# A change to a kernel

A Trainium2 kernel in raw Bass. Each change is traced through the code before it is run; then its result is given, and at the end why.

## The inputs

From the reference program:

~~~python
D_MODEL = 1024
BATCH = 1
SEQ = 128
DEPTH = 2
DEC_BATCH = 1
DEC_SEQ = 512
PAST_LEN = 128
GRID_W = 64
Q_BLOCK = 128
EPS = 1e-6
ROPE_THETA = 10000.0
N_MLA = (DEPTH + 1) // 2
N_GQA = DEPTH // 2
MLA_HEADS = 16
MLA_NOPE = 64
MLA_ROPE = 32
MLA_V = 64
Q_LORA = 384
KV_LORA = 256
KV_DIM = KV_LORA + MLA_ROPE
MLA_SCALE = 1.0 / math.sqrt(MLA_NOPE + MLA_ROPE)
GQA_HEADS = 16
GQA_KV_HEADS = 4
GQA_GROUP = GQA_HEADS // GQA_KV_HEADS
GQA_HEAD_DIM = 64
GQA_SCALE = 1.0 / math.sqrt(GQA_HEAD_DIM)
N_GROUPS = 4
EXPERTS_PER_GROUP = 4
N_EXPERTS = N_GROUPS * EXPERTS_PER_GROUP
TOP_K = 2
EXPERT_FF = 256
kernel_name = "hybrid_mla_gqa_hmoe_diffusion_step"
_drawn_inputs = setup_inputs
def setup_inputs(seed: int = 0) -> dict:
    key = jax.random.key(seed)
    ks = iter(jax.random.split(key, 40))
    f32 = jnp.float32
    D = D_MODEL
    def nrm(shape, scale):
        return scale * jax.random.normal(next(ks), shape, f32)
    def gain(shape):
        return 1.0 + 0.05 * jax.random.normal(next(ks), shape, f32)
    return {
        "x_prompt": nrm((BATCH, SEQ, D), 1.0),
        "x_sample": nrm((DEC_BATCH, DEC_SEQ, D), 1.0),
        "cache_mla": nrm((DEC_BATCH, N_MLA, PAST_LEN, KV_DIM), 1.0),
        "cache_gqa": nrm((DEC_BATCH, N_GQA, PAST_LEN, 2, GQA_KV_HEADS, GQA_HEAD_DIM), 1.0),
        "c": nrm((DEC_BATCH, D), 1.0),
        "c_ctx": nrm((D,), 1.0),
        "ada_w": nrm((DEPTH, D, 6 * D), 0.5 * D ** -0.5),
        "ada_b": nrm((DEPTH, 6 * D), 0.01),
        "norm_mix": gain((DEPTH, D)),
        "norm_ffn": gain((DEPTH, D)),
        "mla_w_dq": nrm((N_MLA, D, Q_LORA), D ** -0.5),
        "mla_q_norm": gain((N_MLA, Q_LORA)),
        "mla_w_uq": nrm((N_MLA, Q_LORA, MLA_HEADS * (MLA_NOPE + MLA_ROPE)), Q_LORA ** -0.5),
        "mla_w_dkv": nrm((N_MLA, D, KV_DIM), D ** -0.5),
        "mla_kv_norm": gain((N_MLA, KV_LORA)),
        "mla_w_uk": nrm((N_MLA, KV_LORA, MLA_HEADS, MLA_NOPE), KV_LORA ** -0.5),
        "mla_w_uv": nrm((N_MLA, KV_LORA, MLA_HEADS, MLA_V), KV_LORA ** -0.5),
        "mla_w_o": nrm((N_MLA, MLA_HEADS * MLA_V, D), (MLA_HEADS * MLA_V) ** -0.5),
        "gqa_w_qkv": nrm((N_GQA, D, (GQA_HEADS + 2 * GQA_KV_HEADS) * GQA_HEAD_DIM), D ** -0.5),
        "gqa_q_norm": gain((N_GQA, GQA_HEAD_DIM)),
        "gqa_k_norm": gain((N_GQA, GQA_HEAD_DIM)),
        "gqa_w_o": nrm((N_GQA, GQA_HEADS * GQA_HEAD_DIM, D), (GQA_HEADS * GQA_HEAD_DIM) ** -0.5),
        "moe_w_group": nrm((DEPTH, D, N_GROUPS), D ** -0.5),
        "moe_b_group": nrm((DEPTH, N_GROUPS), 0.01),
        "moe_w_expert": nrm((DEPTH, D, N_EXPERTS), D ** -0.5),
        "moe_b_expert": nrm((DEPTH, N_EXPERTS), 0.01),
        "moe_w_gate": nrm((DEPTH, N_EXPERTS, D, EXPERT_FF), D ** -0.5),
        "moe_w_up": nrm((DEPTH, N_EXPERTS, D, EXPERT_FF), D ** -0.5),
        "moe_w_down": nrm((DEPTH, N_EXPERTS, EXPERT_FF, D), EXPERT_FF ** -0.5),
        "final_norm": gain((D,)),
    }
def setup_inputs(seed=0):
    import zlib
    import numpy as np
    out = dict(_drawn_inputs(seed))
    spreads = {}
    factors = {'cache_mla': 4.451,
     'cache_gqa': 5.08,
     'ada_b': 3.662,
     'mla_q_norm': 8.0,
     'gqa_q_norm': 8.0,
     'moe_b_group': 5.744,
     'moe_b_expert': 8.0}
    for name, (base, spread) in spreads.items():
        noise = np.random.default_rng([zlib.crc32(name.encode()), seed]).standard_normal(out[name].shape)
        drawn = base * np.exp(spread * noise) if base else spread * noise
        out[name] = __import__('jax').numpy.asarray(drawn.astype(out[name].dtype))
    for name, factor in factors.items():
        out[name] = (out[name] * factor).astype(out[name].dtype)
    return out
~~~

## The kernel

This version passes the check below. Parts that the changes do not touch are left out, as marked.

~~~python
from contextlib import ExitStack
import numpy as np
import concourse.bass as bass
from concourse import mybir
F32 = mybir.dt.float32
I32 = mybir.dt.int32
ALU = mybir.AluOpType
ACT = mybir.ActivationFunctionType
AX = mybir.AxisListType
ds = bass.ds
P = 128
D = 1024
KD = D // P
NTILE = 5
# ... lines 15 to 25 left out
NG, EPG = 4, 4
NE = NG * EPG
NR = NG + NE
FF = 256
TOK = NTILE * P
PAIRS = 2 * TOK
SLOT_TILES = (PAIRS - NE) // P + NE
# ... lines 33 to 35 left out
NSLOT = 4
# ... lines 37 to 40 left out
ROUNDS = (SLOT_TILES - 2) // 2
LOOPED = 2 * ROUNDS
MASKED = -3.0e38
C_ID, C_ONE, C_TRI, C_CM = 0, P, 2 * P, 3 * P
C_SM = C_CM + LAT * ROPE
C_CG = C_SM + LAT * ROPE
C_SG = C_CG + LAT * HD
# ... lines 48 to 54 stand in the diff
    return ap.unsqueeze(1).broadcast_to([ap.shape[0], n, ap.shape[1]])
def blast(ap, n):
    return ap.unsqueeze(2).broadcast_to([ap.shape[0], ap.shape[1], n])
def split(ap, a):
    return ap.rearrange("p (a b) -> p a b", a=a)
A_HEADS = HEADS * KEYS + NKEYT * D + 3 * TOK
# ... lines 61 to 65 left out
R_M = R_FREE + NTILE * (NG + NE + NG + NE + 2 * EPG + 4 + NG + 2 * EPG + 2 * NE)
MATRICES = (("dq", "dkv", "uk", "uv", "uq0", "uq1", "wo0", "wo1"), ("qkv0", "qkv1", "qkv2", "gwo0", "gwo1"))
def program(nc, ctx, A, O):
    def sb(name, cols, dt=F32):
        return ctx.enter_context(nc.sbuf_tensor(name, [P, cols], dt))
    def split_rows(ap):
        return ap.rearrange("p (a b) -> p a b", b=P)
    sems = {}
    def S(name, layer=None):
        key = name if layer is None else f"{name}_{layer}"
        if key not in sems:
            sems[key] = ctx.enter_context(nc.semaphore(key))
        return sems[key]
    const = sb("const", C_END)
    X = sb("X", NTILE * D)
    vecb, colb = sb("vecb", P), sb("colb", VB_END)
    cond = sb("cond", 2 * KD)
    modc = sb("modc", 2 * 96)
    modt = sb("modt", P)
    mod_vec = sb("mod_vec", 4 * P)
    gate_rows = sb("gate_rows", 2 * D)
    zeros = sb("zeros", P)
    kvn_row, qkn_row = sb("kvn_row", KVL), sb("qkn_row", 2 * HD)
    rbias, rw = sb("rbias", 2 * NR), sb("rw", KD * NR)
    ring = sb("ring", NSLOT * SLOT)
    ssq, rstd, st = sb("ssq", NTILE), sb("rstd", NTILE), sb("st", 2 * NTILE)
    hst, hsum, hinv = sb("hst", HEADS), sb("hsum", HEADS), sb("hinv", HEADS)
# ... lines 93 to 101 stand in the diff
    def bank(b, n=BANK, at=0):
        return ps[:, b * BANK + at:b * BANK + at + n]
    def ar(at, n):
        return arena[:, at:at + n]
    def xt(t):
        return X[:, ds(t * D, D)]
# ... lines 108 to 119 left out
    e_xs, e_xsT = ar(14000, 2 * D), ar(16048, 2 * D)
    e_sil, e_hid, e_hidT, e_y = ar(18096, 2 * FF), ar(18608, 2 * FF), ar(19120, 2 * FF), ar(19632, 2 * D)
    e_g = ar(4 * D, 4 * D)
# ... lines 123 to 136 left out
    place, uses, order = {}, [0] * NSLOT, []
    def item(name):
        s = len(order) % NSLOT
        uses[s] += 1
        place[name] = (s, 32 * uses[s], len(order))
        order.append(name)
    def use_of(n):
        kind, l, t = order[n]
        if kind in ("gu", "dn"):
            return S("gu_done" if kind == "gu" else "y_done", l), t + 1
        if kind == "ada":
            return S("ada_made"), ADA_ITEMS * l + t + 1
        return S("ring_used"), sum(x[0] not in ("gu", "dn", "ada") for x in order[:n + 1])
    for l in range(2):
# ... lines 151 to 157 left out
        for n in range(-len(order) % NSLOT):
            item(("pad", l, n))
        item(("gu", l, 0))
        for t in range(SLOT_TILES):
            if t + 1 < SLOT_TILES:
                item(("gu", l, t + 1))
            item(("dn", l, t))
        for n in range(-len(order) % NSLOT):
            item(("pad", 2 + l, n))
    def slot_of(name, cols):
        s = place[name][0]
        return ring[:, s * SLOT:s * SLOT + cols]
# ... lines 170 to 175 stand in the diff
        eng.drain().then_inc(S("phase_over"), 1)
        eng.wait_ge(S("phase_over"), 4 * (n + 1))
    rows_of = {"dq": A["mla_w_dq"][0], "dkv": A["mla_w_dkv"][0], "uk": A["mla_w_uk"], "uv": A["mla_w_uv"],
               "uq": A["mla_w_uq"][0], "wo": A["mla_w_o"][0], "qkv": A["gqa_w_qkv"][0], "gwo": A["gqa_w_o"][0]}
    cols_of = {"dq": (QL, 0), "dkv": (KV, 0), "uk": (D, 0), "uv": (D, 0), "uq0": (768, 0), "uq1": (768, 768)}
    for n in (*MATRICES[0], *MATRICES[1]):
        cols_of.setdefault(n, (BANK, BANK * int(n[-1]) if n[-1].isdigit() else 0))
    inputs = [(const[:], A["const"]), (mod_vec[0:MODS, :], A["vec_m"]), (vecb[0:VB_END, :], A["vec_b"]),
              (X[:, 0:D], A["x_prompt"][0]), (split(X[:, D:], LAT), A["x_sample"][0].rearrange("(t p) n -> p t n", p=P)),
              (m_key[:, 0:KV], A["cache_mla"][0, 0]),
              (kvn_row[:], A["mla_kv_norm"][0:1, :].broadcast_to([P, KVL])),
              (qkn_row[:, 0:HD], A["gqa_q_norm"][0:1, :].broadcast_to([P, HD])),
              (qkn_row[:, HD:2 * HD], A["gqa_k_norm"][0:1, :].broadcast_to([P, HD]))]
    for l in range(2):
        inputs.append((rbias[:, l * NR:l * NR + NG], A["moe_b_group"][l:l + 1, :].broadcast_to([P, NG])))
        inputs.append((rbias[:, l * NR + NG:(l + 1) * NR], A["moe_b_expert"][l:l + 1, :].broadcast_to([P, NE])))
    block = ctx.enter_context(nc.Block())
# ... lines 193 to 200 stand in the diff
            kk = src.shape[0] // P
            w = split(ring[:, s * SLOT:s * SLOT + kk * cols], kk)
            src = src.rearrange("(k p) n -> p k n", p=P)
            ha = (kk + 1) // 2
            sp.dma_start(w[:, 0:ha], src[:, 0:ha, off:off + cols]).then_inc(S(f"ring_landed{s}"), 16)
            sp.dma_start(w[:, ha:kk], src[:, ha:kk, off:off + cols]).then_inc(S(f"ring_landed{s}"), 16)
        def load_gu(l, t, e):
            s = place[("gu", l, t)][0]
            w = split(ring[:, s * SLOT:(s + 1) * SLOT], KD)
            for m, name in enumerate(("moe_w_gate", "moe_w_up")):
                src = A[name][l][ds(e, 1)].rearrange("e (k p) n -> p (e k) n", p=P)
                sp.dma_start(w[:, :, m * FF:(m + 1) * FF], src).then_inc(S(f"ring_landed{s}"), 16)
        def load_dn(l, t, e):
            s = place[("dn", l, t)][0]
            w = split(ring[:, s * SLOT:s * SLOT + 2 * D], 2)
            src = A["moe_w_down"][l][ds(e, 1)].rearrange("e (k p) n -> p (e k) n", p=P)
            for k in range(2):
                sp.dma_start(w[:, k:k + 1], src[:, k:k + 1]).then_inc(S(f"ring_landed{s}"), 16)
# ... lines 219 to 225 stand in the diff
            for name in order:
                if name[0] == "pad" and name[1] == l:
                    s, _, n = place[name]
                    free(n)
                    sp.nop().then_inc(S(f"ring_landed{s}"), 32)
        for l in range(2):
            for n in range(ADA_ITEMS) if l == 0 else range(ADA_SPLIT[1], ADA_ITEMS):
                load(("ada", l, n), A["ada_w"][l], BANK, n * BANK)
            for n in MATRICES[l]:
                load((n, l, 0), rows_of[n.rstrip("012")], *cols_of[n])
            if l == 0:
# ... lines 237 to 243 stand in the diff
            e = expert_of(0)
# ... lines 245 to 251 stand in the diff
                load_gu(l, u + 1, e_next)
# ... lines 253 to 270 stand in the diff
            dst = O[0][0] if t == 0 else O[1][0, (t - 1) * P:t * P, :]
            sp.dma_start(dst, e_h[:, t * D:(t + 1) * D]).then_inc(S("results_stored"), 16)
        sp.wait_ge(S("results_stored"), 16 * NTILE)
    @block.gpsimd
    def _(pool):
        pool.memset(zeros[:], 0.0).then_inc(S("zero_made"), 1)
# ... lines 277 to 283 stand in the diff
        nc.gpsimd.tensor_copy(split(m_kT[64:96, :], HEADS), bmid(m_krT[64:96, :], HEADS)).then_inc(S("rope_keys"), 1)
        for l in range(2):
            meet(pool, 2 * l)
            pool.wait_ge(S("routed", l), 1)
# ... lines 288 to 304 stand in the diff
    @block.scalar
    def _(act):
        for dst, src in inputs:
            act.dma_start(dst, src).then_inc(S("inputs"), 16)
        act.wait_ge(S("cols_ready"), 1)
        act.activation(cond[:], colb[:, VB_COND:VB_COND + 2 * KD], ACT.Silu).then_inc(S("cond_ready"), 1)
# ... lines 311 to 351 left out
        def experts(l):
# ... lines 353 to 358 left out
            act.dma_start(split(rw[:], KD)[:, :, 0:NG], A["moe_w_group"][l].rearrange("(k p) n -> p k n", p=P))\
                .then_inc(S("router_landed", l), 16)
            act.dma_start(split(rw[:], KD)[:, :, NG:NR], A["moe_w_expert"][l].rearrange("(k p) n -> p k n", p=P))\
# ... lines 362 to 368 left out
            if l == 0:
                mod_out(1, 0, ADA_SPLIT[0])
            act.wait_ge(S("shifted", l), 1)
            act.activation(r_ex, r_sh, ACT.Exp).then_inc(S("r_exp", l), 1)
            if l == 0:
                mod_out(1, *ADA_SPLIT)
# ... lines 375 to 399 stand in the diff
        def turned_m(t):
            j = t if t > 0 else 5 if t == 0 else 0
            act.wait_ge(S("turned", 0), t + 2)
            if t >= 0:
                for m in range(3):
                    act.activation(m_qlT[:, m * TOK + t * P:m * TOK + (t + 1) * P], bank(4, P, m * P), ACT.Identity,
# ... lines 406 to 432 left out
        def ql(it):
            act.activation(split(qls, 3), split(m_qlT, 3)[:, :, ds(it * P, P)], ACT.Copy).then_inc(S("ql_ready"), 1)
# ... lines 435 to 444 left out
        with act.Fori(0, LAT - 1) as i:
# ... lines 446 to 486 left out
        def q_stage_g(it):
            act.activation(split(qT[:, 0:D], 8), split(g_qT, 8)[:, :, ds(it * P, P)], ACT.Copy).then_inc(S("q_ready", 1), 1)
# ... lines 489 to 492 left out
        with act.Fori(0, LAT - 1) as i:
# ... lines 494 to 502 left out
    def _(dve):
# ... lines 504 to 507 left out
        def modulation(l):
            dve.wait_ge(S("mod_landed", l), 16)
            m = modt[0:MODS, :]
            nc.vector.tensor_tensor(m, m, mod_vec[0:MODS, l * P:(l + 1) * P], ALU.add)
            settle()
            nc.vector.scalar_tensor_tensor(m, m, const[0:MODS, C_SEL:C_SEL + 1], mod_vec[0:MODS, (2 + l) * P:(3 + l) * P],
                                           ALU.add, ALU.mult).then_inc(S("mod_ready", l), 1)
# ... lines 515 to 517 left out
        def row_stats(name):
            dve.wait_ge(S(f"{name}_squared"), NTILE)
            nc.vector.tensor_scalar(st[:, 0:NTILE], ssq[:], 1.0 / D, EPS, ALU.mult, ALU.add).then_inc(S(f"{name}_mean"), 1)
# ... lines 521 to 523 left out
        def norm(l, t):
            if t >= 2:
                dve.wait_ge(S("n_turned", l), t - 1)
            nc.vector.tensor_scalar(xn[l](t), xt(t), rstd[:, t:t + 1], None, ALU.mult).then_inc(S("xn_ready", l), 1)
        def mod_cols(l, t):
# ... lines 529 to 532 left out
            for k in range(KD):
                at = 96 * l + 48 * v + k
                last = nc.vector.tensor_scalar(hT[l](t)[:, k * P:(k + 1) * P], ps[:, k * P:(k + 1) * P],
                                               modc[:, at + 8:at + 9], modc[:, at:at + 1], ALU.mult, ALU.add)
            last.then_inc(S("hT_ready", l), 1)
        def rope(out0, out1, cs, sn):
            nc.vector.tensor_tensor(out0, cs[..., 0], sn[..., 1], ALU.subtract)
            return nc.vector.tensor_tensor(out1, sn[..., 0], cs[..., 1], ALU.add)
        def residual(l, it, kind):
            dve.wait_ge(S("mixed"), tiles_before(l, it) + 1)
            mix = ps[:, 6 * BANK:8 * BANK]
            nc.vector.tensor_tensor(mix, mix, gate_rows[:, kind * D:(kind + 1) * D], ALU.mult)
            settle()
            nc.vector.tensor_tensor(xt(it), xt(it), mix, ALU.add).then_inc(S("mix_out"), 1)
        def heads(l, it, keys, last_mix=None):
            past = tiles_before(l, it)
            for h in range(HEADS + 2):
                if h == 2 and last_mix:
                    last_mix()
                if h < HEADS:
                    dve.wait_ge(S("scored"), past * HEADS + h + 1)
                    nc.vector.tensor_reduce(hst[:, h:h + 1], scores(h, keys), AX.XY, ALU.max, negate=True)\
                        .then_inc(S("max_ready"), 1)
                if 0 <= h - 1 < HEADS:
# ... lines 557 to 560 left out
                    nc.vector.tensor_scalar(pbuf(j, keys), pbuf(j, keys), hinv[:, j:j + 1], None, ALU.mult)\
# ... lines 562 to 571 left out
        def post_m(t):
            dve.wait_ge(S("proj_squared", 0), t + 1)
            nc.vector.tensor_scalar(pst[:, 2:3], pst[:, 0:1], 1.0 / QL, EPS, ALU.mult, ALU.add)
            nc.vector.tensor_scalar(pst[:, 3:4], pst[:, 1:2], 1.0 / KVL, EPS, ALU.mult, ALU.add).then_inc(S("proj_mean", 0), 1)
# ... lines 576 to 582 left out
            nc.vector.tensor_scalar(m_ql[:, (t % 2) * QL:(t % 2 + 1) * QL], bank(2, QL), pst[:, 6:7], None, ALU.mult)
            nc.vector.scalar_tensor_tensor(key[:, 0:KVL], bank(3, KVL), pst[:, 7:8], kvn_row[:], ALU.mult, ALU.mult)
# ... lines 585 to 587 left out
            else:
                cs, sn = m_rope[:, 0:ROPE], m_rope[:, ROPE:2 * ROPE]
                at = (t - 1) * ROPE
                nc.vector.tensor_tensor(cs, pe_, const[:, C_CM + at:C_CM + at + ROPE], ALU.mult)
                nc.vector.tensor_tensor(sn, pe_, const[:, C_SM + at:C_SM + at + ROPE], ALU.mult)
# ... lines 593 to 596 left out
        def post_g(t):
# ... lines 598 to 601 left out
            nc.vector.tensor_tensor(g_a, qk, qk, ALU.mult)
            settle()
            nc.vector.tensor_reduce(pst[:, 0:20], split(g_a, heads_), AX.X, ALU.add)
            settle()
            nc.vector.tensor_scalar(pst[:, 20:40], pst[:, 0:20], 1.0 / HD, EPS, ALU.mult, ALU.add).then_inc(S("proj_mean", 1), 1)
# ... lines 607 to 609 left out
            nc.vector.tensor_tensor(split(qk, heads_), split(qk, heads_), blast(pst[:, 0:20], HD), ALU.mult)
            settle()
            nc.vector.tensor_tensor(split(qk[:, 0:NQ], HEADS), split(qk[:, 0:NQ], HEADS), bmid(qkn_row[:, 0:HD], HEADS), ALU.mult)
            last = nc.vector.tensor_tensor(split(qk[:, NQ:W], KVH), split(qk[:, NQ:W], KVH), bmid(qkn_row[:, HD:2 * HD], KVH),
                                           ALU.mult)
            if t > 0:
                at = (t - 1) * HD
                settle()
                nc.vector.tensor_tensor(split(g_a, heads_), split(qk, heads_), bmid(const[:, C_CG + at:C_CG + at + HD], heads_), ALU.mult)
                nc.vector.tensor_tensor(split(g_b, heads_), split(qk, heads_), bmid(const[:, C_SG + at:C_SG + at + HD], heads_), ALU.mult)
# ... lines 620 to 644 left out
        def q_stage(it):
            if not isinstance(it, int) or it:
                dve.wait_ge(S("q_out"), it + 1)
                pe_ = split(q_tok, HEADS)[:, :, NOPE:QD]
                cos = const[:, ds(it * ROPE + (C_CM - ROPE), ROPE)]
                sin = const[:, ds(it * ROPE + (C_SM - ROPE), ROPE)]
                nc.vector.tensor_tensor(split(q_cos, HEADS), pe_, bmid(cos, HEADS), ALU.mult)
                nc.vector.tensor_tensor(split(q_sin, HEADS), pe_, bmid(sin, HEADS), ALU.mult)
# ... lines 653 to 659 left out
        def attend(l, stage):
# ... lines 661 to 664 left out
            with dve.Fori(1, LAT) as i:
# ... lines 666 to 670 left out
        def routing(l):
            r4 = const[:, C_R4:C_R4 + NG]
            n = [R_FREE]
            def new(cols):
                n[0] += cols
                return e_r[:, n[0] - cols:n[0]]
# ... lines 677 to 679 left out
            T5 = NTILE
            lg, le = new(T5 * NG), new(T5 * NE)
            sc4, t80, ein, e2 = new(T5 * NG), new(T5 * NE), new(T5 * EPG), new(T5 * EPG)
            gm, m1, m2, mx = new(T5), new(T5), new(T5), new(T5)
            og, o1, o2 = new(T5 * NG), new(T5 * EPG), new(T5 * EPG)
            M1, M2, M = new(T5 * NE), new(T5 * NE), new(T5 * NE)
# ... lines 686 to 693 stand in the diff
            lo = split(bank(2, T5 * 32), T5)
            nc.vector.tensor_tensor(split(lg, T5), lo[:, :, 0:NG], bmid(rbias[:, l * NR:l * NR + NG], T5), ALU.add)
            op(nc.vector.tensor_tensor(split(le, T5), lo[:, :, NG:NR], bmid(rbias[:, l * NR + NG:(l + 1) * NR], T5), ALU.add))
            def first_max(oh, v, m):
                op(nc.vector.tensor_reduce(m, split(v, T5), AX.X, ALU.max))
                op(nc.vector.tensor_tensor(split(sc4, T5), split(v, T5), blast(m, NG), ALU.is_equal))
                op(nc.vector.tensor_tensor(split(sc4, T5), split(sc4, T5), bmid(r4, T5), ALU.mult))
                op(nc.vector.tensor_reduce(mx, split(sc4, T5), AX.X, ALU.max))
                op(nc.vector.tensor_tensor(split(oh, T5), split(sc4, T5), blast(mx, NG), ALU.is_equal))
            first_max(og, lg, gm)
            nc.vector.tensor_tensor(split(sh[:, 0:T5 * NG], T5), split(lg, T5), blast(gm, NG), ALU.subtract)
            op(nc.vector.tensor_tensor(t80.rearrange("p (x j) -> p x j", j=EPG), le.rearrange("p (x j) -> p x j", j=EPG),
                                       blast(og, EPG), ALU.mult))
            op(nc.vector.tensor_reduce(split(ein, T5), t80.rearrange("p (t g j) -> p t j g", t=T5, g=NG), AX.X, ALU.add))
            first_max(o1, ein, m1)
            op(nc.vector.scalar_tensor_tensor(e2, o1, MASKED, ein, ALU.mult, ALU.add))
            first_max(o2, e2, m2)
            nc.vector.tensor_tensor(sh[:, T5 * NG:], m2, m1, ALU.subtract).then_inc(S("shifted", l), 1)
            for oh, m in ((o1, M1), (o2, M2)):
                for g in range(NG):
                    nc.vector.tensor_tensor(m.rearrange("p (t g j) -> p t g j", t=T5, g=NG)[:, :, g], split(oh, T5),
                                            blast(split(og, T5)[:, :, g], EPG), ALU.mult)
            settle()
            nc.vector.tensor_tensor(M, M1, M2, ALU.add).then_inc(S("picked", l), 1)
            dve.wait_ge(S("ranked", l), 1)
            op(nc.vector.tensor_copy(rank, bank(3, T5 * NE)))
            nc.vector.tensor_copy(cnt, bank(3, NE, T5 * NE))
            for t in range(1, T5):
                settle()
                nc.vector.tensor_tensor(rank[:, t * NE:(t + 1) * NE], rank[:, t * NE:(t + 1) * NE], cnt, ALU.add)
                settle()
                nc.vector.tensor_tensor(cnt, cnt, bank(3, NE, (T5 + t) * NE), ALU.add)
            settle()
            op(nc.vector.tensor_scalar(nt, cnt, 0.0, None, ALU.is_gt))
            for k in range(1, NTILE):
                op(nc.vector.scalar_tensor_tensor(nt, cnt, float(k * P), nt, ALU.is_gt, ALU.add))
            src = nt
            for k, dst in ((1, cs), (2, c2), (4, cs), (8, c2)):
                nc.vector.tensor_copy(dst[:, 0:k], src[:, 0:k])
                op(nc.vector.tensor_tensor(dst[:, k:NE], src[:, k:NE], src[:, 0:NE - k], ALU.add))
                src = dst
# ... lines 735 to 751 stand in the diff
            op(nc.vector.scalar_tensor_tensor(den, ex[:, T5 * NG:], 1.0, den, ALU.add, ALU.mult))
            op(nc.vector.reciprocal(w_pair[:, 0:T5], den))
            op(nc.vector.tensor_tensor(w_pair[:, T5:], w_pair[:, 0:T5], ex[:, T5 * NG:], ALU.mult))
        w_pair = e_r[:, R_W:R_W + 2 * NTILE]
        def experts(l):
            row_stats(f"ffn{l}")
            dve.wait_ge(S("rows_e", l), 16 * 6)
            for t in range(NTILE):
                v = 0 if t == 0 else 1
                h = e_h[:, t * D:(t + 1) * D]
                nc.vector.scalar_tensor_tensor(h, xt(t), rstd[:, t:t + 1], e_row[:, 2 * v * D:(2 * v + 1) * D], ALU.mult, ALU.mult)
                settle()
                nc.vector.tensor_tensor(h, h, e_row[:, (2 * v + 1) * D:(2 * v + 2) * D], ALU.add).then_inc(S("h_ready", l), 1)
            routing(l)
            def xsT(t, u):
                dve.wait_ge(S("xs_used", l), t + 1)
                nc.vector.tensor_copy(e_xsT[:, (u % 2) * D:(u % 2 + 1) * D], ps[:, 0:D]).then_inc(S("xsT_ready", l), 1)
            def hid(t, u):
                dve.wait_ge(S("sil_ready", l), t + 1)
                c = slice((u % 2) * FF, (u % 2 + 1) * FF)
                nc.vector.tensor_tensor(e_hid[:, c], bank(2 + u % 2, FF, FF), e_sil[:, c], ALU.mult).then_inc(S("hid_ready", l), 1)
            def hidT(t, u):
                dve.wait_ge(S("hid_turned", l), t + 1)
                nc.vector.tensor_copy(e_hidT[:, (u % 2) * FF:(u % 2 + 1) * FF], bank(4, FF)).then_inc(S("hidT_ready", l), 1)
# ... lines 776 to 792 stand in the diff
                v = 0 if t == 0 else 1
                nc.vector.tensor_scalar(a, a, w_pair[:, t:t + 1], None, ALU.mult)
                settle()
                nc.vector.scalar_tensor_tensor(a, b, w_pair[:, NTILE + t:NTILE + t + 1], a, ALU.mult, ALU.add)
                settle()
                nc.vector.tensor_tensor(a, a, gate_rows[:, v * D:(v + 1) * D], ALU.mult)
                settle()
                nc.vector.tensor_tensor(xt(t), xt(t), a, ALU.add).then_inc(S("combined", l), 1)
# ... lines 801 to 812 left out
        for t in range(NTILE):
            nc.vector.scalar_tensor_tensor(e_h[:, t * D:(t + 1) * D], xt(t), rstd[:, t:t + 1], e_row[:, 0:D], ALU.mult, ALU.mult)\
                .then_inc(S("y_ready"), 1)
    @block.tensor
    def _(pe):
        mm = nc.tensor.matmul
        def turn(out, in_, rows=P):
            return nc.tensor.transpose(out, in_, ident[0:rows, 0:rows])
        pe.wait_ge(S("inputs"), 16 * len(inputs))
        turn(bank(7, VB_END), vecb[0:VB_END, :], VB_END).then_inc(S("cols_turned"), 1)
        def ada(l, a, b):
            c = cond[:].rearrange("p (v k) -> p k v", v=2)
            for n in range(a, b):
# ... lines 826 to 828 left out
                w = split(slot_of(("ada", l, n), SLOT), KD)
                for k in range(KD):
                    last = mm(bank(4 + n % 2)[0:2, :], c[:, k], w[:, k], start=k == 0, stop=k == KD - 1)
                last.then_inc(S("ada_made"), 1)
        def turn_mods(l):
            pe.wait_ge(S("mod_ready", l), 1)
            turn(bank(6, MODS), modt[0:MODS, :], MODS).then_inc(S("mod_turned", l), 1)
        def turn_tile(l, t):
# ... lines 837 to 839 left out
            for k in range(KD):
                last = turn(ps[:, k * P:(k + 1) * P], xn[l](t)[:, k * P:(k + 1) * P])
            last.then_inc(S("n_turned", l), 1)
        def project(l, t, parts, out_sem):
# ... lines 844 to 846 left out
            for b, (name, cols) in enumerate(parts):
                if t == 0:
                    wait_landed(pe, (name, l, 0))
                w = split(slot_of((name, l, 0), KD * cols), KD)
                for k in range(KD):
                    last = mm(bank(2 + b, cols), hT[l](t)[:, k * P:(k + 1) * P], w[:, k], start=k == 0, stop=k == KD - 1)
            last.then_inc(S("projected", l), 1)
        def mix(l, it, half):
            name = (MATRICES[l][-2 + half], l, 0)
            w = split(slot_of(name, SLOT), KD)
            for k in range(KD):
                last = mm(bank(6 + half), oT[:, k * P:(k + 1) * P], w[:, k], start=k == 0, stop=k == KD - 1)
            if half:
                last.then_inc(S("mixed"), 1)
        def heads(l, it, keys, score_of, v_of, last_mix=None):
# ... lines 862 to 865 left out
            for n in range(HEADS + 3):
# ... lines 867 to 876 left out
                if 0 <= n - 2 < HEADS:
# ... lines 878 to 881 left out
                    for j in range(keys // P):
                        last = turn(ps[:, 4 * BANK + j * P:4 * BANK + (j + 1) * P], pbuf(h, keys)[:, j * P:(j + 1) * P])
# ... lines 884 to 893 left out
        def attend(l, make_q, turn_q, score_of, v_of):
            def tile(it, keys, last, more):
                heads(l, it, keys, score_of, v_of, last)
                if more:
# ... lines 898 to 900 left out
                if more:
# ... lines 902 to 908 left out
            with pe.Fori(1, LAT - 1) as i:
# ... lines 910 to 917 left out
        def turn_keys_m(t):
            j = t if t > 0 else 5 if t == 0 else 0
            if t >= 0:
                pe.wait_ge(S("proj_out", 0), t + 1)
                pe.wait_ge(S("turned_out", 0), t + 1)
                for m in range(3):
                    turn(bank(4, P, m * P), m_ql[:, (t % 2) * QL + m * P:(t % 2) * QL + (m + 1) * P])
            key = m_key[:, j * KV:(j + 1) * KV]
            for m in range(2):
                turn(bank(5, P, m * P), key[:, m * P:(m + 1) * P])
            turn(ps[0:ROPE, 5 * BANK + 2 * P:5 * BANK + 3 * P], key[:, KVL:KV]).then_inc(S("turned", 0), 1)
        def turn_keys_g(t):
            W = NQ + NK
            if t >= 0:
                pe.wait_ge(S("qk_ready"), t + 1)
                pe.wait_ge(S("turned_out", 1), t + 1)
                for m in range(8):
                    turn(ps[:, 5 * BANK + m * P:5 * BANK + (m + 1) * P], g_qk[:, (t % 2) * W + m * P:(t % 2) * W + (m + 1) * P])
# ... lines 936 to 939 left out
            for h in range(KVH):
                last = turn(ps[0:HD, 7 * BANK + h * P:7 * BANK + (h + 1) * P], k[:, h * HD:(h + 1) * HD])
# ... lines 942 to 995 left out
        def turn_q(it):
# ... lines 997 to 999 left out
            for h in range(HEADS):
                last = turn(ps[0:QD, h * P:(h + 1) * P], q_tok[:, h * QD:(h + 1) * QD])
# ... lines 1002 to 1007 left out
        def pads(l):
            n = sum(x[0] == "pad" and x[1] == l for x in order)
            if n:
                used(n)
        def experts(l):
            def turn_h(t):
# ... lines 1014 to 1016 left out
                for k in range(KD):
                    last = turn(ps[:, k * P:(k + 1) * P], e_h[:, t * D + k * P:t * D + (k + 1) * P])
# ... lines 1019 to 1021 left out
            for t in range(NTILE):
# ... lines 1023 to 1025 left out
                for k in range(KD):
                    last = mm(bank(2, NR, t * 32), e_hT[:, (t % 2) * D + k * P:(t % 2) * D + (k + 1) * P], rw[:, k * NR:(k + 1) * NR],
                              start=k == 0, stop=k == KD - 1)
                last.then_inc(S("logits", l), 1)
            if l == 0:
                ada(1, 0, ADA_SPLIT[0])
            pe.wait_ge(S("picked", l), 1)
            M = e_r[:, R_M:R_M + NTILE * NE]
            mm(bank(3, NTILE * NE), tri, M, start=True, stop=True)
            mm(bank(3, NTILE * NE, NTILE * NE), ones, M, start=True, stop=True).then_inc(S("ranked", l), 1)
# ... lines 1036 to 1042 stand in the diff
                    last = turn(ps[:, k * P:(k + 1) * P], e_xs[:, (u % 2) * D + k * P:(u % 2) * D + (k + 1) * P])
                last.then_inc(S("xs_used", l), 1)
            def gate_up(t, u, more=0):
                pe.wait_ge(S("xsT_ready", l), t + 1)
                wait_landed(pe, ("gu", l, u), more)
                w = split(slot_of(("gu", l, u), SLOT), KD)
                for k in range(KD):
                    last = mm(bank(2 + u % 2), e_xsT[:, (u % 2) * D + k * P:(u % 2) * D + (k + 1) * P], w[:, k],
                              start=k == 0, stop=k == KD - 1)
                last.then_inc(S("gu_done", l), 1)
            def turn_hid(t, u):
                pe.wait_ge(S("hid_ready", l), t + 1)
                for k in range(2):
                    last = turn(bank(4, P, k * P), e_hid[:, (u % 2) * FF + k * P:(u % 2) * FF + (k + 1) * P])
                last.then_inc(S("hid_turned", l), 1)
            def down(t, u, more=0):
                pe.wait_ge(S("hidT_ready", l), t + 1)
                pe.wait_ge(S("y_out", l), t + 1)
                wait_landed(pe, ("dn", l, u), more)
                w = split(slot_of(("dn", l, u), 2 * D), 2)
                for n in range(2):
                    for k in range(2):
                        last = mm(bank(6 + n), e_hidT[:, (u % 2) * FF + k * P:(u % 2) * FF + (k + 1) * P],
                                  w[:, k, n * BANK:(n + 1) * BANK], start=k == 0, stop=k == 1)
                last.then_inc(S("y_done", l), 1)
            turn_rows(0, 0, 0)
# ... lines 1069 to 1086 stand in the diff
        turn_mods(1)
        meet(pe, 1)
        projection(1, (("qkv0", BANK), ("qkv1", BANK), ("qkv2", BANK)), turn_keys_g, S("qk_ready"))
        pe.wait_ge(S("turned_out", 1), NKEYT)
        def score_g(h):
            half = slice(64 * (h % 2), 64 * (h % 2) + 64)
# ... lines 1093 to 1101 left out
def constants():
    c = np.zeros((P, C_END), np.float32)
    c[:, C_ID:C_ID + P] = np.eye(P)
    c[:, C_ONE:C_ONE + P] = 1.0
    c[:, C_TRI:C_TRI + P] = np.triu(np.ones((P, P)), 1)
    t = np.arange(LAT * P)
    row, col = (t // GRID_W).astype(np.float32), (t % GRID_W).astype(np.float32)
    for dim, at_c, at_s in ((ROPE, C_CM, C_SM), (HD, C_CG, C_SG)):
        axis = dim // 2
        inv = np.power(np.float32(10000.0), -np.arange(0, axis, 2, dtype=np.float32) / np.float32(axis)).astype(np.float32)
        ang = np.concatenate([row[:, None] * inv, col[:, None] * inv], axis=1)
        for f, at in ((np.cos, at_c), (np.sin, at_s)):
            v = np.repeat(f(ang).astype(np.float32), 2, axis=1).reshape(LAT, P, dim)
# ... lines 1115 to 1120 stand in the diff
    import concourse.bacc as bacc
    from concourse.bass_utils import run_bass_kernel_spmd
    a = {n: np.ascontiguousarray(np.asarray(x)) for n, x in inputs.items()}
    small = ("c", "c_ctx", "ada_b", "norm_mix", "norm_ffn", "mla_q_norm")
    lay = {n: x for n, x in a.items() if n not in small}
    one = np.ones((KD, P), np.float32)
    bias = [np.concatenate([a["ada_b"][l].reshape(-1, P)] * 2) for l in range(2)]
    gain = [np.concatenate([one, a["norm_mix"][l].reshape(KD, P), one, one, a["norm_ffn"][l].reshape(KD, P), one] * 2)
            for l in range(2)]
    lay["vec_m"] = np.ascontiguousarray(np.concatenate(bias + gain, axis=1))
    lay["vec_b"] = np.concatenate([a["c_ctx"].reshape(-1, P), a["c"].reshape(-1, P), a["mla_q_norm"].reshape(-1, P)])
    lay["mla_w_uk"] = a["mla_w_uk"].reshape(KVL, HEADS * NOPE)
    lay["mla_w_uv"] = a["mla_w_uv"].reshape(KVL, HEADS * VD)
    lay["const"] = constants()
    nc = bacc.Bacc("TRN2", target_bir_lowering=False, num_devices=1)
    A = {n: nc.dram_tensor(f"in_{n}", x.shape, mybir.dt.from_np(x.dtype), kind="ExternalInput").ap() for n, x in lay.items()}
    shapes = ((1, P, D), (1, LAT * P, D), (1, 1, P, KV), (1, 1, P, 2, KVH, HD))
    O = [nc.dram_tensor(f"out_{i}", s, F32, kind="ExternalOutput").ap() for i, s in enumerate(shapes)]
# ... lines 1139 to 1142 left out
~~~

## The check

Each version is built for the chip and then run in the instruction-level simulator with its race detector on. The run must end, and the outputs must be finite and agree with the reference within bounds. A version can fail by a data race, a semaphore race, a deadlock, NaN or inf, wrong values, a read of memory that it has not written, or a refusal by the build. The simulator fills memory that was never written with NaN and refuses most reads of bytes that still belong to an earlier tile.

## Change 1, to the kernel above

~~~diff
--- before.py
+++ after.py
@@ -48,7 +48,8 @@
 C_R4 = C_SG + LAT * HD
 C_TI = C_R4 + NG
 C_SEL = C_TI + SLOT_TILES
-C_END = C_SEL + 1
+C_RND = C_SEL + 1
+C_END = C_RND + ROUNDS
 MODS = 2 * 6 * KD
 VB_COND, VB_QN, VB_END = 0, 16, 19
 def bmid(ap, n):
@@ -93,9 +94,9 @@
     pst = sb("pst", 3 * (HEADS + KVH))
     arena = sb("arena", ARENA)
     expert, slot_i = sb("expert", SLOT_TILES, I32), sb("slot_i", 2 * NTILE, I32)
+    rounds = sb("rounds", 2, I32)
     ps = ctx.enter_context(nc.psum_tensor("ps", [P, 8 * BANK], F32))
-    hs = nc.dram_tensor("slot_rows", (SLOT_TILES * P, D), F32).ap()
-    ys = nc.dram_tensor("slot_out", (SLOT_TILES * P, D), F32).ap()
+    slots = nc.dram_tensor("slot_rows", (SLOT_TILES * P, D), F32).ap()
     modraw = [nc.dram_tensor(f"mod_raw{l}", (2, 6 * D), F32).ap() for l in range(2)]
     modrow = [nc.dram_tensor(f"mod_rows{l}", (2, 6, D), F32).ap() for l in range(2)]
     ident, ones, tri = const[:, C_ID:C_ID + P], const[:, C_ONE:C_ONE + P], const[:, C_TRI:C_TRI + P]
@@ -170,6 +171,9 @@
     def wait_landed(pe, name, more=0):
         s, v, _ = place[name]
         pe.wait_ge(S(f"ring_landed{s}"), more + v)
+    def rounds_needed(eng, l):
+        eng.wait_ge(S("routed", l), 1)
+        return eng.value_load(rounds[0:1, 0:1], min_val=1, max_val=ROUNDS)
     def tiles_before(l, it):
         return it + NTILE * l
     def meet(eng, n):
@@ -193,8 +197,17 @@
     @block.sync
     def _(sp):
         def free(n):
-            if n >= NSLOT:
+            if n >= NSLOT and not (order[n - NSLOT][0] in ("gu", "dn") and order[n][0] not in ("gu", "dn")):
                 sp.wait_ge(*use_of(n - NSLOT))
+        def fill_slots(l, R):
+            last = place[("dn", l, SLOT_TILES - 1)][2]
+            for n in range(last - NSLOT + 1, last + 1):
+                kind, _, t = order[n]
+                sp.wait_ge(S("gu_done" if kind == "gu" else "y_done", l), R * 2 + (t - LOOPED + 1))
+                sp.nop().then_inc(S("slots_used"), 1)
+                with sp.Fori(0, ROUNDS) as i:
+                    with sp.If(i >= R):
+                        sp.nop().then_inc(S(f"ring_landed{n % NSLOT}"), 32)
         def load(name, src, cols, off):
             s, _, n = place[name]
             free(n)
@@ -219,7 +232,7 @@
         def load_rows(l, t, u, used=None):
             if used is not None:
                 sp.wait_ge(S("xs_used", l), used)
-            sp.dma_start(e_xs[:, (u % 2) * D:(u % 2 + 1) * D], hs[ds(t * P, P), :]).then_inc(S(f"xs_landed{u % 2}", l), 16)
+            sp.dma_start(e_xs[:, (u % 2) * D:(u % 2 + 1) * D], slots[ds(t * P, P), :]).then_inc(S(f"xs_landed{u % 2}", l), 16)
         def expert_of(t):
             return sp.value_load(expert[0:1, ds(t, 1)], min_val=0, max_val=NE - 1)
         def pads(l):
@@ -237,7 +250,7 @@
                 for n in range(ADA_SPLIT[1]):
                     load(("ada", 1, n), A["ada_w"][1], BANK, n * BANK)
             pads(l)
-            sp.wait_ge(S("routed", l), 1)
+            R = rounds_needed(sp, l)
             sp.wait_ge(S("rows_scattered", l), 16 * 2 * NTILE)
             load_rows(l, 0, 0)
             load_rows(l, 1, 1)
@@ -245,7 +258,7 @@
             if l == 0:
                 sp.wait_ge(S("ada_made"), ADA_ITEMS + ADA_SPLIT[1])
             load_gu(l, 0, e)
-            def turn(t, u):
+            def turn(t, u, before=None):
                 e, e_next = expert_of(t), expert_of(t + 1)
                 if u:
                     sp.wait_ge(S("gu_done", l), t)
@@ -253,18 +266,21 @@
                 if u + 2 < SLOT_TILES:
                     load_rows(l, t + 2, u, t + 1)
                 if u >= 2:
-                    sp.wait_ge(S("y_done", l), t - 1)
+                    sp.wait_ge(S("y_done", l), t - 1 if before is None else before)
                 load_dn(l, u, e)
             for t in range(2):
                 turn(t, t)
             with sp.Fori(1, ROUNDS) as i:
-                for u in range(2):
-                    turn(i * 2 + u, u + 2)
+                with sp.If(i < R):
+                    for u in range(2):
+                        turn(i * 2 + u, u + 2)
+            before = sp.value_load(rounds[0:1, 1:2], min_val=1, max_val=LOOPED - 1)
             for t in range(LOOPED, SLOT_TILES - 1):
-                turn(t, t)
-            e = expert_of(SLOT_TILES - 1)
-            sp.wait_ge(S("y_done", l), SLOT_TILES - 2)
+                turn(R * 2 + (t - LOOPED), t, before if t == LOOPED else R * 2 + (t - LOOPED - 1))
+            e = expert_of(R * 2 + (SLOT_TILES - 1 - LOOPED))
+            sp.wait_ge(S("y_done", l), R * 2 + (SLOT_TILES - 2 - LOOPED))
             load_dn(l, SLOT_TILES - 1, e)
+            fill_slots(l, R)
             pads(2 + l)
         for t in range(NTILE):
             sp.wait_ge(S("y_ready"), t + 1)
@@ -277,7 +293,7 @@
         pool.wait_ge(S("zero_made"), 1)
         pool.wait_ge(S("ada_made"), ADA_ITEMS)
         for t in range(SLOT_TILES):
-            pool.dma_start(split_rows(hs[t * P:(t + 1) * P, :]), bmid(zeros[:], KD)).then_inc(S("table_zeroed"), 16)
+            pool.dma_start(split_rows(slots[t * P:(t + 1) * P, :]), bmid(zeros[:], KD)).then_inc(S("table_zeroed"), 16)
         pool.wait_ge(S("table_zeroed"), 16 * SLOT_TILES)
         pool.wait_ge(S("turned_out", 0), NKEYT)
         pool.wait_ge(S("state_stored", 0), 16)
@@ -288,17 +304,16 @@
             for t in range(NTILE):
                 for c in range(2):
                     pool.indirect_dma_start(
-                        hs, bass.IndirectOffsetOnAxis(ap=slot_i[:, 2 * t + c:2 * t + c + 1], axis=0),
+                        slots, bass.IndirectOffsetOnAxis(ap=slot_i[:, 2 * t + c:2 * t + c + 1], axis=0),
                         e_h[:, t * D:(t + 1) * D], None).then_inc(S("rows_scattered", l), 16)
             pool.wait_ge(S("rows_scattered", l), 16 * 2 * NTILE)
-            pool.wait_ge(S("y_stored0", l), 16 * ((SLOT_TILES + 1) // 2 + 1))
-            pool.wait_ge(S("y_stored1", l), 16 * (SLOT_TILES // 2 + 1))
+            pool.wait_ge(S("last_stored"), 32 * (l + 1))
             for t in range(NTILE):
                 if t >= 2:
                     pool.wait_ge(S("combined", l), t - 1)
                 for c in range(2):
                     pool.indirect_dma_start(
-                        e_g[:, (2 * (t % 2) + c) * D:(2 * (t % 2) + c + 1) * D], None, ys,
+                        e_g[:, (2 * (t % 2) + c) * D:(2 * (t % 2) + c + 1) * D], None, slots,
                         bass.IndirectOffsetOnAxis(ap=slot_i[:, 2 * t + c:2 * t + c + 1], axis=0))\
                         .then_inc(S(f"gathered{t % 2}", l), 16)
             meet(pool, 2 * l + 1)
@@ -375,25 +390,28 @@
             def sil(t, u):
                 act.wait_ge(S("gu_done", l), t + 1)
                 act.activation(e_sil[:, (u % 2) * FF:(u % 2 + 1) * FF], bank(2 + u % 2, FF), ACT.Silu).then_inc(S("sil_ready", l), 1)
-            def y_out(t, u, r):
+            def y_out(t, u, r, last=False):
                 act.wait_ge(S("y_done", l), t + 1)
                 act.wait_ge(S(f"y_stored{u % 2}", l), r * 16 + 16)
                 y = e_y[:, (u % 2) * D:(u % 2 + 1) * D]
                 act.activation(y, ps[:, 6 * BANK:8 * BANK], ACT.Copy).then_inc(S("y_out", l), 1)
                 act.wait_ge(S("y_out", l), t + 2)
-                act.dma_start(ys[ds(t * P, P), :], y).then_inc(S(f"y_stored{u % 2}", l), 16)
+                stored = S("last_stored") if last else S(f"y_stored{u % 2}", l)
+                act.dma_start(slots[ds(t * P, P), :], y).then_inc(stored, 16)
             act.drain().then_inc(S("y_out", l), 1)
             for b in range(2):
                 act.drain().then_inc(S(f"y_stored{b}", l), 16)
+            R = rounds_needed(act, l)
             sil(0, 0)
             with act.Fori(0, ROUNDS) as i:
-                for u in range(2):
-                    sil(i * 2 + (u + 1), u + 1)
-                    y_out(i * 2 + u, u, i)
-            for t in range(LOOPED, SLOT_TILES):
-                if t + 1 < SLOT_TILES:
-                    sil(t + 1, t + 1)
-                y_out(t, t, t // 2)
+                with act.If(i < R):
+                    for u in range(2):
+                        sil(i * 2 + (u + 1), u + 1)
+                        y_out(i * 2 + u, u, i)
+            for k in range(SLOT_TILES - LOOPED):
+                if k + 1 < SLOT_TILES - LOOPED:
+                    sil(R * 2 + (k + 1), k + 1)
+                y_out(R * 2 + k, k, R + k // 2, k >= SLOT_TILES - LOOPED - 2)
         r_sh, r_ex = e_r[:, R_SH:R_SH + NTILE * (NG + 1)], e_r[:, R_EX:R_EX + NTILE * (NG + 1)]
         act.wait_ge(S("inputs"), 16 * len(inputs))
         squares("mix0", m_junk)
@@ -686,8 +704,9 @@
             den, gw = new(T5), new(T5)
             cnt, nt, cs, c2 = new(NE), new(NE), new(NE), new(NE)
             te, te1 = new(SLOT_TILES * NE), new(SLOT_TILES)
-            slots = new(2 * T5)
+            place_ = new(2 * T5)
             rank = new(T5 * NE)
+            need, rnd = new(ROUNDS), new(1)
             assert n[0] <= 1600, n[0]
             sh, ex = e_r[:, R_SH:R_SH + T5 * (NG + 1)], e_r[:, R_EX:R_EX + T5 * (NG + 1)]
             dve.wait_ge(S("logits", l), T5)
@@ -735,17 +754,21 @@
             nc.vector.tensor_tensor(split(te, SLOT_TILES), blast(const[:, C_TI:C_TI + SLOT_TILES], NE), bmid(c2, SLOT_TILES),
                                     ALU.is_ge)
             op(nc.vector.tensor_tensor(cs, c2, nt, ALU.subtract))
+            nc.vector.tensor_scalar(need, const[:, C_RND:C_RND + ROUNDS], c2[:, NE - 1:NE], None, ALU.is_lt)
             nc.vector.tensor_reduce(te1, split(te, SLOT_TILES), AX.X, ALU.add)
             op(nc.vector.tensor_scalar(cs, cs, float(P), None, ALU.mult))
             op(nc.vector.tensor_tensor(split(t80, T5), split(rank, T5), bmid(cs, T5), ALU.add))
             op(nc.vector.tensor_tensor(M1, M1, t80, ALU.mult))
             nc.vector.tensor_tensor(M2, M2, t80, ALU.mult)
-            sl = slots.rearrange("p (t c) -> p c t", c=2)
+            sl = place_.rearrange("p (t c) -> p c t", c=2)
             settle()
             nc.vector.tensor_reduce(sl[:, 0], split(M1, T5), AX.X, ALU.add)
             nc.vector.tensor_reduce(sl[:, 1], split(M2, T5), AX.X, ALU.add)
+            nc.vector.tensor_reduce(rnd, need, AX.X, ALU.add)
             op(nc.vector.tensor_scalar(te1, te1, float(NE - 1), None, ALU.min))
-            nc.vector.tensor_copy(slot_i[:], slots)
+            nc.vector.tensor_copy(slot_i[:], place_)
+            nc.vector.tensor_copy(rounds[:, 0:1], rnd)
+            nc.vector.tensor_scalar(rounds[:, 1:2], rnd, 2.0, -1.0, ALU.mult, ALU.add)
             nc.vector.tensor_copy(expert[:], te1).then_inc(S("routed", l), 1)
             dve.wait_ge(S("r_exp", l), 1)
             op(nc.vector.tensor_reduce(den, split(ex[:, 0:T5 * NG], T5), AX.X, ALU.add))
@@ -776,17 +799,19 @@
             xsT(0, 0)
             hid(0, 0)
             xsT(1, 1)
+            R = rounds_needed(dve, l)
             with dve.Fori(0, ROUNDS) as i:
-                for u in range(2):
-                    hidT(i * 2 + u, u)
-                    xsT(i * 2 + (u + 2), u)
-                    hid(i * 2 + (u + 1), u + 1)
-            for t in range(LOOPED, SLOT_TILES):
-                hidT(t, t)
-                if t + 2 < SLOT_TILES:
-                    xsT(t + 2, t)
-                if t + 1 < SLOT_TILES:
-                    hid(t + 1, t + 1)
+                with dve.If(i < R):
+                    for u in range(2):
+                        hidT(i * 2 + u, u)
+                        xsT(i * 2 + (u + 2), u)
+                        hid(i * 2 + (u + 1), u + 1)
+            for k in range(SLOT_TILES - LOOPED):
+                hidT(R * 2 + k, k)
+                if k + 2 < SLOT_TILES - LOOPED:
+                    xsT(R * 2 + (k + 2), k)
+                if k + 1 < SLOT_TILES - LOOPED:
+                    hid(R * 2 + (k + 1), k + 1)
             for t in range(NTILE):
                 dve.wait_ge(S(f"gathered{t % 2}", l), 32 * (t // 2 + 1))
                 a, b = (e_g[:, (2 * (t % 2) + c) * D:(2 * (t % 2) + c + 1) * D] for c in range(2))
@@ -1036,7 +1061,7 @@
             if l == 0:
                 ada(1, *ADA_SPLIT)
                 pads(0)
-            pe.wait_ge(S("routed", l), 1)
+            R = rounds_needed(pe, l)
             def turn_rows(t, u, r):
                 pe.wait_ge(S(f"xs_landed{u % 2}", l), r * 16 + 16)
                 for k in range(KD):
@@ -1069,18 +1094,19 @@
             gate_up(0, 0)
             turn_rows(1, 1, 0)
             with pe.Fori(0, ROUNDS) as i:
-                for u in range(2):
-                    turn_hid(i * 2 + u, u)
-                    gate_up(i * 2 + (u + 1), u + 1, i * 32)
-                    turn_rows(i * 2 + (u + 2), u, i + 1)
-                    down(i * 2 + u, u, i * 32)
-            for t in range(LOOPED, SLOT_TILES):
-                turn_hid(t, t)
-                if t + 1 < SLOT_TILES:
-                    gate_up(t + 1, t + 1)
-                if t + 2 < SLOT_TILES:
-                    turn_rows(t + 2, t, t // 2 + 1)
-                down(t, t)
+                with pe.If(i < R):
+                    for u in range(2):
+                        turn_hid(i * 2 + u, u)
+                        gate_up(i * 2 + (u + 1), u + 1, i * 32)
+                        turn_rows(i * 2 + (u + 2), u, i + 1)
+                        down(i * 2 + u, u, i * 32)
+            for k in range(SLOT_TILES - LOOPED):
+                turn_hid(R * 2 + k, k)
+                if k + 1 < SLOT_TILES - LOOPED:
+                    gate_up(R * 2 + (k + 1), k + 1, R * 32)
+                if k + 2 < SLOT_TILES - LOOPED:
+                    turn_rows(R * 2 + (k + 2), k, R + (k // 2 + 1))
+                down(R * 2 + k, k, R * 32)
         experts(0)
         pads(2)
         ada(1, ADA_SPLIT[1], ADA_ITEMS)
@@ -1115,6 +1141,7 @@
             c[:, at:at + LAT * dim] = v.transpose(1, 0, 2).reshape(P, LAT * dim)
     c[:, C_R4:C_R4 + NG] = NG - np.arange(NG)
     c[:, C_TI:C_TI + SLOT_TILES] = np.arange(SLOT_TILES)
+    c[:, C_RND:C_RND + ROUNDS] = SLOT_TILES - LOOPED + 2 * np.arange(ROUNDS)
     c[0:MODS, C_SEL] = [(r // KD) % 6 in (1, 4) for r in range(MODS)]
     return c
 def kernel(**inputs):
~~~

### Trace

1. Hunks in order.
 - Constants: `C_RND` adds ROUNDS columns to `const`.
 - `rounds` ([P,2] int32) is new, and DRAM `hs` and `ys` become one tensor, `slots`.
 - `rounds_needed` waits on `routed` and loads R.
 - sync: `free` skips some waits, and `fill_slots` adds increments to `ring_landed{s}`. Row loads read `slots`. The loop runs under `If(i < R)`, and the tail is indexed by R*2.
 - gpsimd: scatter and gather both use `slots`, and the wait becomes `last_stored`.
 - scalar: `y_out` gains `last`, and the tail counts k = 0..2.
 - vector: `need`, `rnd` and `rounds` are made, and the tail counts k.
 - tensor: loop under `If`, tail counting k with `more` = R*32.
 - constants: `C_RND` is filled.

2. Sizes. PAIRS = 1280, and SLOT_TILES = 1264 // 128 + 16 = 9 + 16 = 25. ROUNDS = 23 // 2 = 11, LOOPED = 22, so the tail has three tiles.

3. Is R right? `need` compares 3 + 2i with the tile total `c2[:, NE-1]` using `is_lt`, and `rnd` sums it. Total 10 gives 3, 5, 7, 9, so R = 4. Total 25 gives R = 11. Tiles run number 2R + 3, which is at least the total; an odd total equals it and an even total leaves one spare tile. `need` is followed by `op(... cs, cs, float(P) ...)` and `rnd` by `op(... te1 ...)` before their readers. The `rounds` writes precede the `expert` copy that increments `routed`, beside the existing `slot_i` write. The bounds 1..11 and 1..21 (2R-1) hold.

4. May `slots` serve both ways? Tile t is loaded, turned by the PE, projected, and only then stored: `y_out` waits `y_done` t+1, which comes after `xs_landed` for tile t. Rows of tile t+1 or t+2 are disjoint. In layer 1 unscattered rows hold finite old outputs. The zeroing is closed by `table_zeroed`.

5. Does `last_stored` cover every store? The k = 1 store waits `y_stored1` >= 16R+16, which is all R loop stores plus the initial drain. The k = 2 store waits `y_stored0` >= 16(R+1)+16, covering the loop and k = 0. The k = 1 and k = 2 stores add 32, and gpsimd waits 32(l+1). Earlier stores are thus finished before the last ones are issued, and the gather is ordered.

6. Row loads in the tail: u = 22 gives `load_rows(2R+2, 22, 2R+1)`, parity 0. The PE at k = 0 waits `xs_landed0` >= (R+1)*16+16 = 16(R+2). Even tiles 0..2R+2 number R+2, so the count fits.

7. Ring positions, counted from an aligned `gu` 0: gu0 at 0, gu1 at 1, dn0 at 2, gu2 at 3, dn1 at 4, gu3 at 5, dn2 at 6. In general gu(t+1) is at 2t+1 and dn(t) at 2t+2 for t up to 23. At t = 24 the test `t + 1 < SLOT_TILES` fails, so dn24 takes position 49, not 50. Slots: gu23 45 -> 1, dn22 46 -> 2, gu24 47 -> 3, dn23 48 -> 0, dn24 49 -> 1.

8. Tail by sync against tail by tensor. Sync loads u = 22, 23 and finally `load_dn(l, SLOT_TILES - 1, e)`. Tensor uses places k = 0, 1, 2.
 - gate_up k+1 = 1: slot 1; sync's gu23: slot 1. k+1 = 2: slot 3; gu24: slot 3. Both agree.
 - down k = 0: dn0, slot 2; dn22: slot 2. k = 1: dn1, slot 0; dn23: slot 0. Both agree.
 - down k = 2: dn2, position 6, slot 2; sync's dn24 is in slot 1. They disagree. The removed code called `down(t, t)` with t = 24 and so used slot 1.

9. What does that last wait do? Let slot 2 have b uses before dn0. `place` for dn2 is 32(b+2), so the PE waits `ring_landed2` >= 32(b+2+R). The loads into slot 2 are dn0, dn2, ..., dn(2R), i.e. R+1 of them, reaching 32(b+1+R). The wait is 32 short.

10. Is it a hang, then? `fill_slots` starts with n at position 46, dn22: it waits `y_done` >= 2R+1, met by `down(2R)`, and then adds 32 to `ring_landed2` for each i >= R. With R <= 10 the first such nop releases the PE. With R = 11 none is added and the PE waits for ever, but that needs 24 or 25 tiles. With about 80 pairs per expert and 16 experts the total should be well below this, so the hang is unlikely.

11. What is read after release? Slot 2 holds the down weights of tile 2R, while tile 2R+2's weights lie in slot 1. If the total is odd, tile 2R+2 is real, and its outputs normally use another expert's weights: wrong but finite. If the total is even, that tile is spare and the values do no harm.

12. Who waits for the dn24 load into slot 1? It increments `ring_landed1`, and the PE last waited on that for gu(2R+1), before this load. The final `down` waits on `ring_landed2`. So `y_done` = 2R+3 no longer implies that the slot 1 load has landed. `fill_slots` at n = 49 waits only that `y_done`, then adds nops.

13. Next write to slot 1: after two pads at positions 50 and 51 (slots 2 and 3), layer 1's loads start at slot 0, then slot 1 (position 53). `free` skips its wait because position 49 is `dn` and the new item is not. `sp.dma_start(w[:, 0:ha], ...)` therefore writes slot 1 bytes that the dn24 DMAs also write, with no wait on their completion in between. Both are on the sync queue, but the Trainium skill's page on DMA states that one engine or queue does not order two DMAs; only the full completion semaphore does. This is an unordered write against a write, present for every R <= 10 regardless of the parity of the total.

14. Remaining places. The fill count is 32(11-R) per slot over positions 46..49, one position per slot, which restores the totals. For the other three slots the waits cover the readers. The `before` value 2R-1 equals t-1 at tile 2R. Space: 13 more `const` and `rounds` columns and 12 arena columns are small; `R_FREE` is left out, so the 1600 assert cannot be totalled.

15. Weighing. The fault is the PE's last `down` naming dn2 (slot 2) while sync fills dn24 (slot 1). The unawaited slot 1 load collides with layer 1's load into the same bytes on every likely routing, and it is met in mid-run. Wrong values follow only for an odd total and show at the comparison; a hang needs R = 11. The forecast is a data race, with wrong values next.

Verdict before the run: it fails with a data race (chance of passing: 5 in 100).

### Result

The version failed with a data race.

~~~text
RaceCondition: Single-core race (core 0)
WRITE(ring) without proper synchronization with prior op WRITE(ring) that updates ring_landed1 to 496, but this WRITE only waited on ring_landed1 >= 480. Both are SDMA packets (numbered per (queue, engine) ring, over the whole run, in the order their producers registered them): prior is packets on HWDGE queue of SP (qSPDynamicHW) engines 0,1,2,3,4,5,6,7,8,9,10,11,12,13,14,15 (#135 on engine 0); current is packets on HWDGE queue of SP (qSPDynamicHW) engines 0,1,2,3,4,5,6,7,8,9,10,11,12,13,14,15 (#139 on engine 0): same ring (engine 0), but no packet from #135 up to (not including) #139 carries  [cut]
Prior Instruction I-474 :  SP DMACopy out=[dt.float32@ring_set+4096:[[16384, 128], [1, 1024]], R64[SP_bcreg0_lo:SP_bcreg0_hi]] in=[dt.float32@in_moe_w_down_set:R[SP_tmp_472][[1024, 128], [1, 1024]], R64[SP_bcreg0_lo:SP_bcreg0_hi]] queue=qSPDynamicHW mode=Copy oob_is_err=True cce_op=AluOpType.bypass single_packet=False ant_dge_precooked=True  update:S[ring_landed1]+=16
Current Instruction I-542 :  SP DMACopy out=[dt.float32@ring_set+4096:[[16384, 128], [512, 4], [1, 512]]] in=[dt.float32@in_ada_w_set+6295040:[[6144, 128], [786432, 4], [1, 512]]] queue=qSPDynamicHW mode=Copy oob_is_err=True cce_op=AluOpType.bypass single_packet=False ant_dge_precooked=True  update:S[ring_landed1]+=16
Prior Instruction Traceback:
  File 
~~~

## Trying a fix

Steps 8, 9, 12 and 13 found this. The prior write, I-474, is tile 2R+2's `load_dn` into slot 1, raising `ring_landed1` to 496; I-542, a layer 1 `ada_w` load, waited only for 480. The last `down` must name the last `dn` place and count its skipped rounds.

~~~diff
--- before.py
+++ after.py
@@ -169,7 +169,7 @@
         s = place[name][0]
         return ring[:, s * SLOT:s * SLOT + cols]
-    def wait_landed(pe, name, more=0):
+    def wait_landed(pe, name, more=0, skipped=0):
         s, v, _ = place[name]
-        pe.wait_ge(S(f"ring_landed{s}"), more + v)
+        pe.wait_ge(S(f"ring_landed{s}"), more + (v - skipped))
     def rounds_needed(eng, l):
         eng.wait_ge(S("routed", l), 1)
@@ -1081,8 +1081,8 @@
                     last = turn(bank(4, P, k * P), e_hid[:, (u % 2) * FF + k * P:(u % 2) * FF + (k + 1) * P])
                 last.then_inc(S("hid_turned", l), 1)
-            def down(t, u, more=0):
+            def down(t, u, more=0, skipped=0):
                 pe.wait_ge(S("hidT_ready", l), t + 1)
                 pe.wait_ge(S("y_out", l), t + 1)
-                wait_landed(pe, ("dn", l, u), more)
+                wait_landed(pe, ("dn", l, u), more, skipped)
                 w = split(slot_of(("dn", l, u), 2 * D), 2)
                 for n in range(2):
@@ -1107,5 +1107,8 @@
                 if k + 2 < SLOT_TILES - LOOPED:
                     turn_rows(R * 2 + (k + 2), k, R + (k // 2 + 1))
-                down(R * 2 + k, k, R * 32)
+                if k + 1 < SLOT_TILES - LOOPED:
+                    down(R * 2 + k, k, R * 32)
+                else:
+                    down(R * 2 + k, SLOT_TILES - 1, R * 32, ROUNDS * 32)
         experts(0)
         pads(2)
~~~

With b uses of slot 1 before the experts, the last place holds 32(b+13). Less 32*11, plus 32R, this is 32(b+R+2): the R+1 gate loads and the final down load. `y_done` then follows that landing, and `fill_slots` waits for it before slot 1 is written again. Tile 24 keeps buffer parity 0. The main risk is a fault in layer 1 that this stop hid; the recounted places there agree. Chance of passing: 86 in 100.

The patched version passed the check.

The pass shows that the race is gone and that layer 1 hid no further fault on this input; the patched version was not run on a chip. The patch cures the fault: the last `down` now reads the slot that sync filled and waits for that load. It gives up no part of the change, and the wait replaces one that named another slot. No other printed place needs mending. Other values of R, 11 among them, rest on the arithmetic alone.

## Why change 1 failed

The rule is that a shared queue does not order a later DMA's write after an earlier DMA's write; a wait for the earlier one's full completion count does. It comes from the Trainium skill's page on DMA.

Before the change the tail called `down(t, t)` with t = 24. That call awaited the last load in its own slot, so `y_done` carried its landing on to sync. In the changed version `free` skips its wait after a `gu` or `dn` item and leans on `fill_slots`, which waits only for that `y_done`. The last `down` now names the place of `dn` 2, so it raises `y_done` without having awaited the load in slot 1.

A chip could be harmed too: the late load can overwrite layer 1's weights, and an odd tile count uses wrong down weights (not run).

The trace in hindsight. Steps 7, 8, 12 and 13 decided it.

Step 4's "hold finite old outputs" is not true of every unscattered row: the rows of tiles that layer 0 did not run still hold the zeros written at the start. They are finite too, so nothing turns on it.

Step 5 has a false sentence: "Earlier stores are thus finished before the last ones are issued". The k = 1 store waits only on `y_stored1`, so the k = 0 store may still be in flight then; it is awaited before the k = 2 store, so the gather stays ordered.

Step 10's "about 80 pairs per expert" is the mean, 1280 / 16; it does not bound the tile total, so that the hang was unlikely was an estimate. Layer 1's load was reached, so layer 0 had R at most 10 and did not hang. Whether its tile count was odd stays open. The patched version has neither the wrong slot of step 11 nor the 32 shortfall of step 9.

To carry over. When a loop's tail is re-indexed so that fewer trips run, check for each tail item that producer and consumer name the same ring slot and count. The last item matters most where the alternating order breaks, as `dn` 24 follows `dn` 23 with no `gu` between.
